# A change to a kernel

A Trainium2 kernel in raw Bass. Each change is traced through the code before it is run; then its result is given, and at the end why.

## The inputs

From the reference program:

~~~python
D_MODEL = 1024
BATCH = 1
SEQ = 512
DEPTH = 2
DEC_BATCH = 1
DEC_SEQ = 32
PAST_LEN = 256
CHUNK = 64
HEAD_DIM = 64
N_HEADS_A = 8
N_HEADS_B = 8
WIDTH_A = N_HEADS_A * HEAD_DIM
WIDTH_B = N_HEADS_B * HEAD_DIM
MIX_WIDTH = WIDTH_A + WIDTH_B
IDX_HEADS = 8
IDX_DIM = 64
TOPK_MAX = 256
Q_BLOCK = 128
N_BUCKETS = 32
T5_MAX_DISTANCE = 128
D_FF = 2816
CONV_WIDTH = 3
EPS = 1e-6
PROJ_SPLITS = (WIDTH_A, WIDTH_A, WIDTH_A, WIDTH_B, WIDTH_B, WIDTH_B, IDX_HEADS * IDX_DIM, IDX_DIM, IDX_HEADS)
PROJ_WIDTH = 3 * WIDTH_A + 3 * WIDTH_B + IDX_HEADS * IDX_DIM + IDX_DIM + IDX_HEADS
kernel_name = "hybrid_stickbreaking_dsa_convffn_step"
_drawn_inputs = setup_inputs
def setup_inputs(seed: int = 0) -> dict:
    key = jax.random.key(seed)
    ks = jax.random.split(key, 20)
    f32 = jnp.float32
    nrm = lambda k, shape, s=1.0: jax.random.normal(k, shape, f32) * s
    return {
        "x_prompt": nrm(ks[0], (BATCH, SEQ, D_MODEL)),
        "x_sample": nrm(ks[1], (DEC_BATCH, DEC_SEQ, D_MODEL)),
        "cache_a_k": nrm(ks[2], (DEPTH, DEC_BATCH, PAST_LEN, N_HEADS_A, HEAD_DIM)),
        "cache_a_v": nrm(ks[3], (DEPTH, DEC_BATCH, PAST_LEN, N_HEADS_A, HEAD_DIM)),
        "cache_b_k": nrm(ks[4], (DEPTH, DEC_BATCH, PAST_LEN, N_HEADS_B, HEAD_DIM)),
        "cache_b_v": nrm(ks[5], (DEPTH, DEC_BATCH, PAST_LEN, N_HEADS_B, HEAD_DIM)),
        "cache_idx_k": nrm(ks[6], (DEPTH, DEC_BATCH, PAST_LEN, IDX_DIM)),
        "state_ffn_conv": nrm(ks[7], (DEPTH, DEC_BATCH, CONV_WIDTH - 1, 2 * D_FF)),
        "rel_bias": nrm(ks[8], (N_BUCKETS, N_HEADS_B), 0.5),
        "norm1": 1.0 + nrm(ks[9], (DEPTH, D_MODEL), 0.01),
        "w_in": nrm(ks[10], (DEPTH, D_MODEL, PROJ_WIDTH), D_MODEL ** -0.5),
        "q_norm": 1.0 + nrm(ks[11], (DEPTH, HEAD_DIM), 0.01),
        "k_norm": 1.0 + nrm(ks[12], (DEPTH, HEAD_DIM), 0.01),
        "w_out": nrm(ks[13], (DEPTH, MIX_WIDTH, D_MODEL), MIX_WIDTH ** -0.5),
        "norm2": 1.0 + nrm(ks[14], (DEPTH, D_MODEL), 0.01),
        "w_up": nrm(ks[15], (DEPTH, D_MODEL, 2 * D_FF), D_MODEL ** -0.5),
        "conv_w": nrm(ks[16], (DEPTH, CONV_WIDTH, 2 * D_FF), CONV_WIDTH ** -0.5),
        "conv_b": nrm(ks[17], (DEPTH, 2 * D_FF), 0.01),
        "w_down": nrm(ks[18], (DEPTH, D_FF, D_MODEL), D_FF ** -0.5),
    }
def setup_inputs(seed=0):
    import zlib
    import numpy as np
    out = dict(_drawn_inputs(seed))
    spreads = {}
    factors = {'q_norm': 8.0, 'k_norm': 6.074, 'norm2': 3.924, 'conv_b': 4.445}
    for name, (base, spread) in spreads.items():
        noise = np.random.default_rng([zlib.crc32(name.encode()), seed]).standard_normal(out[name].shape)
        drawn = base * np.exp(spread * noise) if base else spread * noise
        out[name] = __import__('jax').numpy.asarray(drawn.astype(out[name].dtype))
    for name, factor in factors.items():
        out[name] = (out[name] * factor).astype(out[name].dtype)
    return out
~~~

## The kernel

This version passes the check below. Parts that the changes do not touch are left out, as marked.

~~~python
from contextlib import ExitStack
import math
import numpy as np
import concourse.bass as bass
from concourse import mybir
F32 = mybir.dt.float32
F32R = mybir.dt.float32r
BF16 = mybir.dt.bfloat16
ALU = mybir.AluOpType
ACT = mybir.ActivationFunctionType
P = 128
DM, SEQ, DEPTH, DEC, PAST = 1024, 512, 2, 32, 256
CHUNK, HD, NH, IDX_HEADS = 64, 64, 8, 8
DFF = 2816
EPS = 1e-6
N_BUCKETS, T5_MAX = 32, 128
TOK = SEQ + DEC
HALF = TOK // 2
KT = DM // P
PAIRS = NH // 2
QB = SEQ // P
KS = PAST + DEC
SKB = 3
TOPK_P = min(256, SEQ // 4)
TOPK_S = min(256, (PAST + DEC) // 4)
FT = DFF // P
PARTS = [8, 8, FT - 16]
UFT = 2 * FT
BIG = float(2.0 ** 100)
OUTSIDE = -3.0e38
TAKEN = -3.35e38
TAKEN_MAX = -3.2e38
EARLY = 3
AHEAD = KT - 2
X_CHUNKS = 4
LINE = 640
REL0 = 511
ZCAP = 40.0
COLS = [SEQ - c * P for c in range(QB)]
WOFF = [sum((b + 1) * P for b in range(c)) for c in range(QB + 1)]
def t5_bucket_of(rel):
    half, exact = N_BUCKETS // 2, N_BUCKETS // 4
    base = half if rel > 0 else 0
    n = abs(rel)
    if n < exact:
        return base + n
    large = exact + int(np.float32(np.log(np.float32(n / exact)) / np.float32(math.log(T5_MAX / exact)))
                        * np.float32(half - exact))
    return base + min(large, half - 1)
def constants():
    k, q = np.arange(P)[:, None], np.arange(P)[None, :]
    ident = (k == q)
    f = np.stack([ident, np.ones((P, P)), (k // HD == q // HD)]).astype(np.float32)
    neg = np.stack([-(k >= q).astype(np.float32), -np.ones((P, P))]).astype(np.float32)
    rep = (k % DEC == q % DEC) & (k < DEC)
    b = np.stack([ident, np.where(k >= q, -BIG, 0.0), rep]).astype(np.float32)
    hot = np.zeros((N_BUCKETS, LINE), np.float32)
    for r in range(LINE):
        hot[t5_bucket_of(r - REL0), r] = 1.0
    return f, neg, b, hot
class Events:
    def __init__(self, sem, keys, by=1):
        by_layer = keys if isinstance(keys, dict) else {l: keys for l in range(DEPTH)}
        self.sem = sem
        self.nth = {}
        for l in range(DEPTH):
            for k in by_layer[l]:
                assert (l, k) not in self.nth
                self.nth[(l, k)] = (len(self.nth) + 1) * by
        self.total = len(self.nth) * by
    def at(self, layer, key):
        return self.nth[(layer, key)]
    def last(self, layer, key):
        return self.nth[(layer - 1, key)]
def product(kind, i):
    return [("G", kind, i, 0), ("G", kind, i, 1)]
B_TILES = [(2 * p + e, b) for p in range(PAIRS) for b in range(QB) for e in range(2)] + [("s", 0), ("s", 1)]
# ... lines 78 to 81 left out
    def take():
        half = halves.pop(0)
        if half[3] == 1:
            leave.append(("E", *half[1:3]))
        return [half]
    def left():
        unit = leave.pop(0)
        if unit[1] in ("ak", "bv"):
            turn.append(("T", *unit[1:]))
        return [unit]
    def turned():
        return [turn.pop(0)] if turn else []
# ... lines 94 to 107 left out
def b_phase():
    n = len(B_TILES) // 2
    first, half, after = ({j: [] for j in range(n + 1)} for _ in range(3))
    for q in range(PAIRS - 1):
        p, j = q + 1, QB * q
        k = product("bk", p)
        first[j] += [("BR", j)]
        half[j] += (k[0:1] if q else []) + [("N", "bq", p), ("Y", "bq", p)]
        first[j + 1] += [("M", "bq", p), ("W", "bq", p), ("BR", j + 1)]
        half[j + 1] += [k[1], ("E", "bk", p)]
        after[j + 1] += [("S", "bk", p)]
        first[j + 2] += [("N", "bk", p), ("BR", j + 2), ("Y", "bk", p), ("M", "bk", p), ("W", "bk", p)]
        first[j + 3] += [("T", "bk", p - 1), ("BR", j + 3)]
        if p < PAIRS - 1:
            later = product("bq", p + 1)
            half[j + 2] += [later[0]]
            half[j + 3] += [later[1], ("E", "bq", p + 1)]
            after[j + 3] += [("S", "bq", p + 1)]
    last = QB * (PAIRS - 1)
    value = product("bv", PAIRS - 1)
    half[last - 2] += [value[0]]
    half[last] += [value[1], ("E", "bv", PAIRS - 1)]
    first[last + 1] += [("T", "bk", PAIRS - 1), ("T", "bv", PAIRS - 1)]
    half[last + 2] += [("G", "wo", 0, 0)]
    half[last + 4] += [("G", "wo", 1, 0)]
    for j in range(last, n):
        first[j] += [("BR", j)]
    for j in (0, 4, 4, 8, 8):
        first[j] += [("TOPK", 1)]
    for j in (3, 3, 7, 7):
        after[j] += [("TOPK", 1)]
    for p, j in enumerate((1, 1, 5, 9)):
        after[j] += [("QS", p)]
    for j in range(KT // 2):
        after[(9, 11, 11, 12)[j]] += [("O", j)]
    s = []
    for j in range(n + 1):
        if j < n:
            s += [("BL", j), ("BX", 2 * j), ("BX", 2 * j + 1)]
        s += first[j] + half[j]
        if j >= 2 and B_TILES[2 * j - 4][1] == QB - 1:
            s += [("BV", (j - 2) // QB)]
        if j:
            s += [("BT", 2 * j - 2), ("BT", 2 * j - 1)]
        s += after[j]
    s += [("BV", "s")]
    return s
def layer_steps(l):
    halves = product("ik", 0)
    norm = [("R", 1), ("Y", "R", 1), ("M", "R", 1), ("E", "ik", 0)]
    s = [("LK", "i"), halves[0], halves[1], ("LG",)]
    s += product("iq", 0) + norm if l == 0 else norm + product("iq", 0)
    s += [("E", "iq", 0)] + product("iq", 1) + [("E", "iq", 1), ("kci",), ("LK", "a"), ("T", "ik", 0), ("IDX", 0, 0)]
    for p, unit in enumerate((("iq", 2), ("iq", 3), ("av", 0))):
        halves = product(*unit)
        s += [halves[0], ("IDX", p, 1), halves[1], ("E", *unit), ("IDX", p + 1, 0)]
        if l == 0:
            s += [("tile", h) for h in ((0, 1, 2), (3, 4, 5), (6, 7))[p]]
    halves = product("av", 1)
    s += [("kc", "a"), ("LK", "b"), halves[0], ("IDX", PAIRS - 1, 1), halves[1]]
    s += [("T", "av", 0), ("E", "av", 1), ("TOPK", 1)]
    s += product("av", 2) + [("T", "av", 1), ("E", "av", 2), ("kc", "b"), ("LK", "p"), ("TOPK", 1)]
    s += product("aq", 0) + [("T", "av", 2), ("E", "aq", 0), ("TOPK", 1)] + product("ak", 0) + [("E", "ak", 0), ("TOPK", 1)]
    s += product("av", 3) + [("E", "av", 3), ("par",), ("TOPK", 1)]
    for st in a_phase():
        s.append(st)
        if l == 0 and st[0] == "AX" and st[1] < 2:
            s += [("strip", 2 * st[1]), ("strip", 2 * st[1] + 1)] + [("sbias", 4 * st[1] + i) for i in range(4)]
        if st == ("AP", NH - 1):
            s += [("strip", h) for h in range(NH // 2, NH)]
    s += b_phase()
    s += [("O", j) for j in range(KT // 2, KT)]
    s += [("G", "wo", 0, 1), ("E", "wo", 0), ("X", 2, 0), ("G", "wo", 1, 1), ("E", "wo", 1), ("X", 2, 1)]
    for m in range(2, KT):
        s += product("wo", m) + [("E", "wo", m), ("X", 2, m)]
    f = 0
    for part, n in enumerate(PARTS):
        for j in range(n):
            if f + j == 0:
                s += product("ua", 0) + [("R", 2), ("Y", "R", 2), ("M", "R", 2), ("E", "ua", 0)]
            elif j:
                s += product("ua", f + j) + [("E", "ua", f + j)]
            s += product("ug", f + j) + [("E", "ug", f + j)]
            if j < n - 1:
                s += [("F", f + j)]
        f += n
        last = part == len(PARTS) - 1
        if not last:
            s += product("ua", f) + [("F", f - 1), ("E", "ua", f)]
        else:
            s += [("F", f - 1)]
        down = [product("wd", part * KT + m) for m in range(KT)]
        if last:
            down[0:2] = [[down[0][0], down[1][0], down[0][1]], [down[1][1]]]
        for m in range(KT):
            s += down[m]
            if last and l == DEPTH - 1 and m:
                s += [("YT", m - 1)]
            s += [("E", "wd", part * KT + m)]
            if last and m < AHEAD:
                s += [("X", 1, m)] if l < DEPTH - 1 else []
            if last and m == 2:
                s += [("tail",)]
    return s
def schedule():
    bodies = [layer_steps(l) for l in range(DEPTH)]
    units = [st[1:3] for st in bodies[0] if st[0] == "G" and st[3] == 1]
# ... lines 215 to 222 left out
        for st in body:
# ... lines 224 to 232 left out
    return units, out
def ring_before(i, n, slots, total=None):
    if i >= slots:
        return True, i - slots
    return False, max(j for j in range(n) if j % slots == i % slots)
def trunk(nc, io, out):
    units, steps = schedule()
    NU = len(units)
    unit_no = {u: n for n, u in enumerate(units)}
    RAW, SPLIT = 2, 2
    def of_layers(wanted, name=lambda st: st):
        return {l: [name(st) for at, st in steps if at == l and wanted(st)] for l in range(DEPTH)}
# ... lines 245 to 251 left out
        early = ("G", "iq", 1)
# ... lines 253 to 265 left out
    with ctx:
        def sb(name, shape, dt=F32):
            return ctx.enter_context(nc.sbuf_tensor(name, shape, dt))
        def sem(name):
            return ctx.enter_context(nc.semaphore(name))
# ... lines 271 to 273 left out
        with ExitStack() as early:
            def eb(name, shape, dt=F32):
                return early.enter_context(nc.sbuf_tensor(name, shape, dt))
# ... lines 277 to 279 left out
        with ExitStack() as pro:
            x_nat = pro.enter_context(nc.sbuf_tensor("x_nat", [P, QB, DM], F32))
            xs_nat = pro.enter_context(nc.sbuf_tensor("xs_nat", [DEC, DM], F32))
        act_hi = sb("act_hi", [P, PARTS[0], TOK], F32R)
        act_lo = sb("act_lo", [P, PARTS[0], TOK], F32R)
        strip = sb("strip", [P, NH, SEQ])
        bias_s = sb("bias_s", [P, 2, KS])
        raw = sb("raw", [P, RAW, KT, P])
        w_hi = sb("w_hi", [P, SPLIT, KT, P], F32R)
        w_lo = sb("w_lo", [P, SPLIT, KT, P], F32R)
        q_t = sb("q_t", [P, 2, TOK])
        k_t = sb("k_t", [P, 2, TOK])
        ik_t = sb("ik_t", [P, TOK])
        iks_t = sb("iks_t", [P, KS])
        q_smp = sb("q_smp", [P, PAIRS, 2, DEC])
        ks_t = {"a": sb("ksa_t", [P, PAIRS, KS]), "b": sb("ksb_t", [P, PAIRS, KS])}
        vs_nat = {"a": sb("vsa", [P, SKB, NH * HD]), "b": sb("vsb", [P, SKB, NH * HD])}
        cache = sb("cache", [P, 2, NH * HD])
# ... lines 298 to 306 left out
        with ExitStack() as same:
            work = same.enter_context(nc.sbuf_tensor("work", [P, WOFF[QB]], F32))
# ... lines 309 to 331 left out
        U = TOK + 4
# ... lines 333 to 337 left out
        g_ps = [ctx.enter_context(nc.psum_tensor(f"g_ps{i}", [P, 2, 512], F32)) for i in range(2)]
        a_pair = [ctx.enter_context(nc.psum_tensor(f"a_ps{i}", [P, 2, 512], F32)) for i in range(2)]
        a_ps = [a_pair[i // 2][:, i % 2, :] for i in range(4)]
        slots = g_ps + a_pair
        def gslot(l, key):
            return slots[slot_of[(l, key)]]
        line_dram = nc.dram_tensor("bias_line", (NH, LINE), F32, kind="Internal").ap()
        turns_dram = nc.dram_tensor("bias_turns", (NH, P, LINE), F32, kind="Internal").ap()
        def ev(name, keys, by=1):
            return Events(sem(name), keys, by)
        def loaded_at(n):
            return 16 * (n // RAW + 1)
        loaded = [sem(f"loaded{i}") for i in range(RAW)]
        hi_done = sem("hi_done")
        lo_done = sem("lo_done")
        g_full = ev("g_full", ends)
        g_free = [ev(f"g_free{i}", {l: [key for at, key in slot_uses[i] if at == l] for l in range(DEPTH)}) for i in range(4)]
        par_in = ev("par_in", ["p"], 16 * 5)
        gains_in = ev("gains_in", ["g"], 32)
        cache_in = {k: ev("cache_in_" + k, ["k"], 32 if k == "i" else 16) for k in "abi"}
        vcache_in = {k: ev("vcache_in_" + k, ["v"], 16) for k in "ab"}
        x_keys = of_layers(lambda st: st[0] == "X")
# ... lines 360 to 371 left out
        t_done = ev("t_done", of_layers(lambda st: st[0] == "T"))
        rows_out = ev("rows_out", [("ik",)] + [(n, p) for n in ("ak", "bk") for p in range(PAIRS)], 32)
        v_out = ev("v_out", ["a", "b"], 48)
        ikdup = ev("ikdup", ["i"], 32)
        kc_done = ev("kc_done", ["i", "a", "b"])
        IB = QB + 1
        itiles = [(p, b, e) for p in range(PAIRS) for b in range(1, IB) for e in range(2)]
        def score_of(b):
            if b == QB:
                return score[0:DEC, WOFF[QB] - P:]
            return score[:, WOFF[b] - P:WOFF[b + 1] - P]
# ... lines 383 to 398 left out
        o_out = ev("o_out", [("a", p) for p in range(PAIRS)] + [("a", "s")] + [("b", p) for p in range(PAIRS)] + [("b", "s")])
        btiles = B_TILES
        bl_full = ev("bl_full", btiles)
        b_max = ev("b_max", btiles)
        b_exp = ev("b_exp", btiles)
        b_rcp = ev("b_rcp", list(range(len(btiles) // 2)))
        b_nrm = ev("b_nrm", btiles)
        bt_full = ev("bt_full", btiles)
        bt_out = ev("bt_out", btiles)
        o_hi = ev("o_hi", list(range(KT)))
        o_split = ev("o_split", list(range(KT)))
        c_tap = ev("c_tap", [(n, f) for f in range(FT) for n in ("ua", "ug")])
        c_done = ev("c_done", [(n, f) for f in range(FT) for n in ("ua", "ug")])
        silu = ev("silu", list(range(FT)))
        a_prod = ev("a_prod", list(range(FT)))
        a_hi = ev("a_hi", list(range(FT)))
        a_lo = ev("a_lo", list(range(FT)))
# ... lines 416 to 432 left out
        def gview(l, key, parts=P):
            return gslot(l, key)[0:parts, :, 0:HALF]
        def halves(ap):
            return ap.rearrange("p (a b) -> p a b", a=2)
        def unit_shape(n):
            kind, i = units[n]
            if kind == "ik":
                return KT, HD + IDX_HEADS
            if kind == "wd":
                return PARTS[i // KT], P
            return KT, P
        def unit_source(l, n):
# ... lines 445 to 455 left out
            else:
                W = NH * HD
# ... lines 458 to 463 left out
        def q_slot(kind, p):
            return q_use.index((kind, p)) % 2
        def k_slot(kind, p):
            return k_use.index((kind, p)) % 2
        def swap_of(kind, p):
            return strip[:, NH // 2 + (q_slot(kind, p) if kind == "aq" else 2 + k_slot(kind, p)), :]
        def rows_source(kind, p):
            if kind in ("av", "bv"):
                return (nraw, vb)[p % 2][:]
            return k_t[:, k_slot(kind, p), :]
        def z_view(c):
            bank, off = [(0, 0), (1, 0), (2, 0), (1, COLS[1])][c]
            return a_ps[bank][:, off:off + COLS[c]]
        def w_view(t, c):
            off = [0, 512, 1024, 512 + COLS[1]][c]
            return t[:, off:off + COLS[c]]
        ZB = [(0, 512), (512, 512), (1024, 256)]
        SPLIT_W = [512, COLS[1], 256]
        sp_hi = act_hi[:, PAIRS:KT, :].rearrange("p a b -> p (a b)")
        def relu_of(i):
            return prob[:, i % 4, :]
        def a_wts(h, j):
            o, w = ZB[j]
            if h % 2 == 0:
                return wts[:, o:o + w]
            return prob[:, j, 0:w]
        def bt_bank(i):
            t = btiles[i]
            if t[0] != "s" and t[1] < 2:
                return a_ps[2][:, (i % 2) * 256:(i % 2) * 256 + 256]
            return a_ps[2 + i % 2]
        def pair_weights(w, e, c):
            if w == "b":
                return w_view((wts, work)[e], c)
            bank, off = [(0, 0), (1, 0), (2, 0), (1, COLS[1])][c]
            return a_wts(e, bank)[:, off:off + COLS[c]]
        def prob_f(j):
            return prob[:].rearrange("p a b -> p (a b)")[:, 0:TOK] if j % 2 == 0 else nraw[:]
        def norm_raw(kind):
            return nraw[:] if kind == "bq" else o_t[:, KT - 1, :]
        sq_keys = [st for l, st in steps if st[0] == "S" and l == 0]
        def sq_slot(key):
            return sq[:, sq_keys.index(key) % 2, :]
        def x_high(act, which, j):
            act.activation(prob_f(j), x_t[:, j, :], ACT.Copy, scale=gains[:, which - 1, j:j + 1])
            act.drain()
            act.activation(h_hi[:, j, :], prob_f(j), ACT.Copy).then_inc(xg_done.sem, 1)
        def squares(dve, j):
            part, total = sq[:, 0, :], sq[:, 1, :]
            if j == 0:
                dve.tensor_tensor(total, x_t[:, 0, :], x_t[:, 0, :], ALU.mult)
            else:
                dve.tensor_tensor(part, x_t[:, j, :], x_t[:, j, :], ALU.mult)
                dve.drain()
                dve.tensor_tensor(total, total, part, ALU.add)
            dve.drain()
            if j == KT - 1:
                dve.sem_inc(sqx_done.sem, 1)
        def x_low(pool, j):
            pool.tensor_tensor(h_lo[:, j, :], prob_f(j), h_hi[:, j, :].bitcast(F32), ALU.subtract).then_inc(x_split.sem, 1)
        def norm_width(kind):
            return DM if kind == "R" else HD
        def total_of(l, key):
            return a_pair[0][:, :, 0:HALF] if key[0] == "R" else gview(l, ("N", *key))
        def freed(eng, l, key):
            eng.sem_inc(g_free[slot_of[(l, key)]].sem, 1)
        row_keys = [k for l, k in rows_out.nth if l == 0]
        def prev_rows(eng, l, kind, p):
            i = row_keys.index((kind, p) if kind != "ik" else ("ik",))
            if i:
                eng.wait_ge(rows_out.sem, rows_out.at(l, row_keys[i - 1]))
            else:
                if l:
                    eng.wait_ge(tail_out.sem, tail_out.last(l, "t"))
        def idx_blocks(half):
            return (range(1, 3), range(3, IB))[half]
        def idx_shape(b):
            return (b * P, (b + 1) * P, P) if b < QB else (SEQ, KS, DEC)
        def b_width(t):
            return KS if t[0] == "s" else (t[1] + 1) * P
        o_keys = [k for l, k in o_full.nth if l == 0]
        def o_high(j):
            return act_lo[:, (j + KT // 2) % KT, :]
        def f_place(f):
            part = 0
            while f >= PARTS[part]:
                f -= PARTS[part]
                part += 1
            return part, f
        def v_product(pe, l, w, p):
            if w == "b" or p == 0:
                pe.wait_ge(t_done.sem, t_done.at(l, ("T", w + "v", p if w == "b" else PAIRS - 1)))
            key = o_keys[o_keys.index((w, p)) - 1]
            if o_keys.index((w, p)):
                pe.wait_ge(o_out.sem, o_out.at(l, key))
            for c in range(QB):
                for e in range(2):
                    d = slice(e * HD, (e + 1) * HD)
                    mm = pe.matmul(a_ps[3][d, c * P:SEQ], v_nat[:, c, p * P + e * HD:p * P + (e + 1) * HD], pair_weights(w, e, c),
                                   start=(c == 0), stop=(c == QB - 1), skip_group_check=True)
            mm.then_inc(o_full.sem, 1)
        def sample_values(pe, w, at):
            for p in range(PAIRS):
                for kb in range(SKB):
                    r = P if kb < 2 else DEC
                    for e in range(2):
                        o = at(p, kb) + e * DEC
                        mm = pe.matmul(a_ps[3][e * HD:(e + 1) * HD, p * DEC:(p + 1) * DEC], vs_nat[w][0:r, kb, p * P + e * HD:p * P + (e + 1) * HD],
                                       wts[0:r, o:o + DEC], start=(kb == 0), stop=(kb == SKB - 1), skip_group_check=True)
            return mm
        def user_done(eng, l, kind, p):
            def w(e, key):
                eng.wait_ge(e.sem, e.at(l, key))
# ... lines 577 to 588 left out
        def q_free(eng, l, kind, p):
            same, m = ring_before(q_use.index((kind, p)), len(q_use), 2)
            if same or l:
                user_done(eng, l if same else l - 1, *q_use[m])
        def k_free(eng, l, kind, p):
            same, m = ring_before(k_use.index((kind, p)), len(k_use), 2)
            if same or l:
                user_done(eng, l if same else l - 1, *k_use[m])
        def topk_rounds(dve, l):
            prompt = [(P, score_of(b), excl[:, WOFF[b]:WOFF[b + 1]]) for b in range(1, QB)]
            sample = [(DEC, score_of(QB), excl_s[:])]
            if l:
                dve.wait_ge(bl_full.sem, bl_full.last(l, ("s", 1)))
            for b in range(1, QB):
                dve.memset(score_of(b)[0:CHUNK, b * P + CHUNK:(b + 1) * P], OUTSIDE)
# ... lines 604 to 619 left out
        def o_evac(dve, l, w, h):
            dve.wait_ge(o_full.sem, o_full.at(l, (w, h)))
            if (w, h) == ("a", 0):
                if l:
                    dve.wait_ge(g_full.sem, g_full.last(l, ("G", "wd", 3 * KT - 1)))
            t0 = 0 if w == "a" else PAIRS
            if h == "s":
                dve.tensor_copy(o_t[:, t0:t0 + PAIRS, SEQ:TOK], a_ps[3][:, 0:PAIRS * DEC].rearrange("p (t q) -> p t q", t=PAIRS))
            else:
                dve.tensor_copy(o_t[:, t0 + h, 0:SEQ], a_ps[3])
            dve.drain()
            dve.sem_inc(o_out.sem, 1)
        block = ctx.enter_context(nc.Block())
        @block.sync
        def _(sp):
# ... lines 635 to 645 left out
            for l, st in steps:
# ... lines 647 to 683 left out
                    sp.wait_ge(xg_done.sem, xg_done.at(l, ("X", 1, KT - 1)))
# ... lines 685 to 688 left out
                elif k == "LK":
# ... lines 690 to 708 left out
                    if l:
                        sp.wait_ge(o_out.sem, o_out.last(l, (w, "s")))
                    src = io["cache_a_v" if w == "a" else "cache_b_v"][l][0].rearrange("(t p) h d -> p t (h d)", p=P)
                    sp.dma_start(vs_nat[w][:, 0:2, :], src).then_inc(vcache_in[w].sem, 16)
                elif k == "E" and st[1] == "ik":
                    sp.wait_ge(e_done.sem, e_done.at(l, st))
                    sp.dma_start(ik_t[HD:P, :], ik_t[0:HD, :]).then_inc(ikdup.sem, 16)
                    sp.dma_start(iks_t[HD:P, PAST:KS], ik_t[0:HD, SEQ:TOK]).then_inc(ikdup.sem, 16)
                elif k == "G" and st[1] in ("aq", "ak") and st[3] == 1:
                    kind, p = st[1], st[2]
                    sp.wait_ge(e_done.sem, e_done.at(l, ("E", kind, p)))
# ... lines 720 to 727 left out
                elif k == "T":
# ... lines 729 to 737 left out
                    elif p == PAIRS - 1:
                        for t in range(2):
                            sp.dma_start(out["p_" + kind][l].rearrange("(t p) d -> p t d", p=P)[:, 2 * t:2 * t + 2, :], v_nat[:, 2 * t:2 * t + 2, :]).then_inc(v_out.sem, 16)
                        sp.dma_start(out["s_" + kind][l], vs_nat[kind[0]][0:DEC, 2, :]).then_inc(v_out.sem, 16)
                elif k == "tail":
                    sp.wait_ge(tail_nat_done.sem, tail_nat_done.at(l, "t"))
# ... lines 744 to 750 left out
        def _(act):
            act.wait_ge(pro_in, 112)
            act.wait_ge(pro_full, 1)
            act.activation(cache[0:NH, :, :].rearrange("p a b -> p (a b)")[:, 0:LINE].rearrange("p (a b) -> p a b", a=2),
                           g_ps[0][0:NH, :, 0:LINE // 2], ACT.Copy).then_inc(pro_bias, 1)
            act.wait_ge(pro_set, 1)
            act.preload_act_table_set("natural_log_exp_and_others")
            for l, st in steps:
                k = st[0]
                if k == "C":
                    n = st[1]
                    kt, c = unit_shape(n % NU)
                    act.wait_ge(loaded[n % RAW], loaded_at(n))
                    if n >= SPLIT:
                        before = n - SPLIT
                        act.wait_ge(g_full.sem, g_full.at(before // NU, ("G", *units[before % NU])))
                    act.activation(w_hi[:, n % SPLIT, 0:kt, 0:c], raw[:, n % RAW, 0:kt, 0:c], ACT.Copy).then_inc(hi_done, 1)
                elif k == "X":
                    _, which, j = st
                    i = x_order.index((l, st))
                    if which == 1 and l == 0:
                        act.wait_ge(pro_free, j + 1)
                    elif which == 1:
# ... lines 774 to 776 left out
                        act.wait_ge(g_full.sem, g_full.last(l, ("G", "ug", FT - 1)))
                    else:
                        act.wait_ge(gains_in.sem, gains_in.at(l, "g"))
                        act.wait_ge(x_new.sem, x_new.at(l, ("wo", j)))
                        act.wait_ge(g_full.sem, g_full.at(l, ("G", "bk", PAIRS - 1)))
                    if i >= 2:
# ... lines 783 to 785 left out
                    act.wait_ge(e_done.sem, e_done.at(l, ("E", st[1], st[2])))
# ... lines 787 to 800 left out
                elif k == "T":
# ... lines 802 to 804 left out
                    if kind in ("av", "bv"):
                        cols = slice(p * P, (p + 1) * P)
                        if p == 0 and kind == "av":
                            if l:
                                act.wait_ge(g_full.sem, g_full.last(l, ("G", "wd", 3 * KT - 1)))
                            if l:
                                act.wait_ge(v_out.sem, v_out.last(l, "b"))
                        if kind == "bv":
                            act.wait_ge(o_full.sem, o_full.at(l, ("a", p)))
                            act.wait_ge(v_out.sem, v_out.at(l, "a"))
                        act.activation(v_nat[:, :, cols], g[:, 0, :].rearrange("p (t c) -> p t c", t=QB), ACT.Copy)
                        if p == 0:
# ... lines 817 to 853 left out
                elif k == "AP":
                    h = st[1]
                    for j in (1, 2, 0):
                        o, w = ZB[j][0], SPLIT_W[j]
                        act.wait_ge(a_sp.sem, a_sp.at(l, (h, j)))
                        if h == 0 and j == 1:
                            if l:
                                act.wait_ge(g_full.sem, g_full.last(l, ("G", "wd", 3 * KT - 1)))
                        act.activation(sp_hi[:, o:o + w], work[:, o:o + w], ACT.Copy).then_inc(s_hi.sem, 1)
                elif k == "AX":
                    h = st[1]
# ... lines 865 to 890 left out
                elif k == "BT":
# ... lines 892 to 895 left out
                    if t[0] == "s":
                        act.activation(wts[:, t[1] * 384:t[1] * 384 + 256], src[:, 0:256], ACT.Copy)
                        act.activation(wts[0:DEC, t[1] * 384 + 256:t[1] * 384 + 384], src[0:DEC, 256:384], ACT.Copy).then_inc(bt_out.sem, 1)
                    else:
                        b = t[1]
# ... lines 901 to 903 left out
                        ins = act.activation(dst, src[:, 0:n * P].rearrange("p (c q) -> p c q", q=P), ACT.Copy)
                        if b == QB - 1:
                            ins = act.activation(w_view(dest, b), src[:, b * P:(b + 1) * P], ACT.Copy)
                        ins.then_inc(bt_out.sem, 1)
                elif k == "O":
                    j = st[1]
                    act.wait_ge(o_out.sem, o_out.at(l, ("a" if j < PAIRS else "b", "s")))
                    if j == 0:
                        act.wait_ge(tk_done.sem, tk_done.at(l, "s"))
                    if j == PAIRS:
                        act.wait_ge(v_out.sem, v_out.at(l, "b"))
                    act.activation(o_high(j), o_t[:, j, :], ACT.Copy).then_inc(o_hi.sem, 1)
                elif k == "QS":
                    pair = st[1]
                    act.wait_ge(r_done.sem, r_done.at(l, ("bq", pair)))
                    act.wait_ge(o_full.sem, o_full.at(l, ("a", "s")))
                    for e in range(2):
                        r = slice(e * HD, (e + 1) * HD)
                        act.activation(q_smp[r, pair, e, :], q_t[r, q_slot("bq", pair), SEQ:TOK], ACT.Copy)
# ... lines 923 to 935 left out
                elif k == "F":
# ... lines 937 to 946 left out
                    if j == 0:
                        if part:
                            act.wait_ge(g_full.sem, g_full.at(l, ("G", "wd", part * KT - 1)))
                        else:
                            act.wait_ge(g_full.sem, g_full.at(l, ("G", "wo", KT - 1)))
                    for lo, src in ((0, cbuf["ua"][:, 0:SEQ]), (SEQ, cbuf["ua"][:, SEQ + 2:U - 2])):
                        ins = act.activation(act_hi[:, j, lo:lo + (SEQ if lo == 0 else DEC)], src, ACT.Copy)
# ... lines 954 to 973 left out
        def _(pe):
# ... lines 975 to 987 left out
            for l, st in steps:
                k = st[0]
                if st[:3] in used:
                    g = gslot(l, st[:3])
                    if not (k == "G" and st[3] == 1):
# ... lines 993 to 998 left out
                        elif slot == 3 and first:
                            pe.wait_ge(o_out.sem, o_out.at(l, ("b", "s")))
                            pe.wait_ge(bt_out.sem, bt_out.at(l, ("s", 1)))
                        elif slot == 3 and turn == 0:
                            pe.wait_ge(pro_free, KT)
                        elif turn:
                            pe.wait_ge(g_free[slot].sem, g_free[slot].at(*mine[turn - 1]))
                if k == "G":
                    n = unit_no[(st[1], st[2])]
                    kind, i = units[n]
                    kt, c = unit_shape(n)
                    s = (l * NU + n) % SPLIT
                    if st[3] == 0:
                        pe.wait_ge(lo_done, l * NU + n + 1)
                    for j in range(st[3] * kt // 2, (st[3] + 1) * kt // 2):
                        xh, xl = h_hi[:, j, :], h_lo[:, j, :]
                        if kind == "ik":
                            pe.wait_ge(x_split.sem, x_split.at(l, ("X", 1, j)))
                        if (kind, i) == ("ua", 0):
                            pe.wait_ge(x_split.sem, x_split.at(l, ("X", 2, j)))
                        if kind == "wd":
                            xh, xl = act_hi[:, j, :], act_lo[:, j, :]
                            if i % KT == 0:
                                pe.wait_ge(a_lo.sem, a_lo.at(l, sum(PARTS[:i // KT]) + j))
                        if kind == "wo":
                            xh, xl = o_high(j), act_hi[:, j, :]
                            if i < 2:
                                pe.wait_ge(o_split.sem, o_split.at(l, j))
                        for a in range(2):
                            mov = slice(a * HALF, (a + 1) * HALF)
                            pe.matmul(g[0:c, a, 0:HALF], w_hi[:, s, j, 0:c], xh[:, mov], start=(j == 0), stop=False)
                            pe.matmul(g[0:c, a, 0:HALF], w_hi[:, s, j, 0:c], xl[:, mov], start=False, stop=False)
                        for a in range(2):
                            mov = slice(a * HALF, (a + 1) * HALF)
                            mm = pe.matmul(g[0:c, a, 0:HALF], w_lo[:, s, j, 0:c], xh[:, mov], start=False, stop=(j == kt - 1))
                    if st[3] == 1:
                        mm.then_inc(g_full.sem, 1)
                elif k == "par":
                    pe.wait_ge(par_in.sem, par_in.at(l, "p"))
                    for i in range(6):
                        mm = pe.transpose(g[:, 0, i * UFT:(i + 1) * UFT], par_nat[:, i, :], ident[0:UFT, 0:UFT])
                    mm.then_inc(g_full.sem, 1)
                elif k == "kc":
                    pe.wait_ge(cache_in[st[1]].sem, cache_in[st[1]].at(l, "k"))
# ... lines 1043 to 1068 left out
                elif k == "T":
# ... lines 1070 to 1073 left out
                        pe.wait_ge(e_done.sem, e_done.at(l, ("E", kind, p)))
                    c = HD + IDX_HEADS if kind == "ik" else P
                    src = rows_source(kind, p)[0:c]
                    for t in range(QB):
                        pe.transpose(g[:, 0, t * P:t * P + c], src[:, t * P:(t + 1) * P], ident[0:c, 0:c])
                    pe.transpose(g[0:DEC, 1, 0:c], src[:, SEQ:TOK], ident[0:c, 0:c]).then_inc(g_full.sem, 1)
                elif k == "tail":
                    pe.wait_ge(a_hi.sem, a_hi.at(l, FT - 1))
# ... lines 1082 to 1084 left out
                elif k == "IDX":
                    p = st[1]
                    pe.wait_ge(e_done.sem, e_done.at(l, ("E", "iq", p)))
                    if st[1:] == (0, 0):
                        pe.wait_ge(ikdup.sem, ikdup.at(l, "i"))
                        pe.wait_ge(kc_done.sem, kc_done.at(l, "i"))
                        if l:
                            pe.wait_ge(o_out.sem, o_out.last(l, ("b", "s")))
                        pe.wait_ge(v_done.sem, v_done.at(l, ("R", 1)))
                        if l:
                            pe.wait_ge(g_free[3].sem, g_free[3].last(l, slot_last[(3, l - 1)]))
                        else:
                            pe.wait_ge(g_free[3].sem, g_free[3].at(l, ("G", "iq", 1)))
                    for b in idx_blocks(st[2]):
                        q0, w, nq = idx_shape(b)
                        for e in range(2):
# ... lines 1101 to 1104 left out
                            keys = ik_t[r, 0:w] if b < QB else iks_t[r, 0:w]
                            pe.matmul(a_ps[i % 4][0:nq, 0:w], q_t[r, q_slot("iq", p), q0:q0 + nq], keys, start=True, stop=True).then_inc(i_full.sem, 1)
                elif k == "AZ":
                    h = st[1]
                    p, e = divmod(h, 2)
                    pe.wait_ge(e_done.sem, e_done.at(l, ("E", "ak", p)))
# ... lines 1111 to 1244 left out
        def _(dve):
# ... lines 1246 to 1257 left out
            for l, st in steps:
# ... lines 1259 to 1332 left out
                    dve.wait_ge(g_full.sem, g_full.at(l, ("G", kind, p)))
# ... lines 1334 to 1350 left out
                            dve.wait_ge(x_split.sem, x_split.at(l, ("X", 1, KT - 1)))
# ... lines 1352 to 1355 left out
                        dve.tensor_tensor(halves(dst), gview(l, ("G", kind, p), c), halves(rstd[0:c, :]), ALU.mult)
# ... lines 1357 to 1359 left out
                            dve.tensor_tensor(halves(ik_t[0:HD, :]), gview(l, ("G", kind, p), HD), halves(rstd[0:HD, :]), ALU.mult)
# ... lines 1361 to 1367 left out
                            dve.wait_ge(sq_done.sem, sq_done.at(l, sq_keys[sq_keys.index(("S", kind, p)) - 1]))
# ... lines 1369 to 1419 left out
                                    dve.wait_ge(g_full.sem, g_full.last(l, ("G", "wd", 3 * KT - 1)))
# ... lines 1421 to 1431 left out
                elif k == "AZ":
# ... lines 1433 to 1439 left out
                    for j in (1, 2, 0):
                        o, w = ZB[j]
                        dve.tensor_scalar(work[:, o:o + w], a_ps[j][:, 0:w], ZCAP, None, ALU.min).then_inc(a_min.sem, 1)
                elif k == "AP":
                    h = st[1]
# ... lines 1445 to 1448 left out
                    dve.wait_ge(s_hi.sem, s_hi.at(l, (h, 0)))
                    dve.tensor_tensor(sp_lo[:, 0:SPLIT_W[0]], work[:, 0:SPLIT_W[0]], sp_hi[:, 0:SPLIT_W[0]].bitcast(F32), ALU.subtract).then_inc(s_lo0.sem, 1)
                elif k == "ASZ":
                    dve.wait_ge(az_full.sem, az_full.at(l, "s"))
                    dve.wait_ge(as_full.sem, as_full.at(l, NH - 1))
                    views = ((P, 0, 512, a_ps[0]), (DEC, 512, 256, a_ps[1]))
                    for j, (r, o, w, z) in enumerate(views):
                        dve.tensor_scalar(work[0:r, o:o + w], z[0:r, 0:w], ZCAP, None, ALU.min).then_inc(a_min.sem, 1)
                elif k == "ASP":
                    views = ((P, 0, 512, a_ps[0]), (DEC, 512, 256, a_ps[1]))
# ... lines 1459 to 1465 left out
                elif k == "BL":
# ... lines 1467 to 1470 left out
                    for i in (2 * st[1], 2 * st[1] + 1):
                        t = btiles[i]
                        w = b_width(t)
                        dve.wait_ge(bl_full.sem, bl_full.at(l, t))
                        if i >= 4:
                            dve.wait_ge(bt_full.sem, bt_full.at(l, btiles[i - 4]))
                        else:
                            dve.wait_ge(x_split.sem, x_split.at(l, ("X", 1, KT - 1)))
# ... lines 1479 to 1482 left out
                        dve.drain()
                        dve.tensor_scalar(stat[:, i % 4, 1:2], stat[:, i % 4, 0:1], -1.0, None, ALU.mult).then_inc(b_max.sem, 1)
                elif k == "BR":
                    j = st[1]
# ... lines 1487 to 1489 left out
                elif k == "BV":
                    o_evac(dve, l, "b", st[1])
                elif k == "O":
                    j = st[1]
                    dve.wait_ge(o_hi.sem, o_hi.at(l, j))
                    dve.tensor_tensor(act_hi[:, j, :], o_t[:, j, :], o_high(j).bitcast(F32), ALU.subtract).then_inc(o_split.sem, 1)
        @block.gpsimd
        def _(pool):
            for l, st in steps:
                k = st[0]
                if k == "C":
                    n = st[1]
                    kt, c = unit_shape(n % NU)
                    pool.wait_ge(hi_done, n + 1)
                    s = n % SPLIT
                    pool.tensor_tensor(w_lo[:, s, 0:kt, 0:c], raw[:, n % RAW, 0:kt, 0:c], w_hi[:, s, 0:kt, 0:c].bitcast(F32), ALU.subtract).then_inc(lo_done, 1)
                elif k == "X":
                    pool.wait_ge(xg_done.sem, xg_done.at(l, st))
                    x_low(pool, st[2])
                elif k == "AP":
                    h = st[1]
                    for j in (1, 2):
                        o, w = ZB[j][0], SPLIT_W[j]
                        pool.wait_ge(s_hi.sem, s_hi.at(l, (h, j)))
                        pool.tensor_tensor(sp_lo[:, o:o + w], work[:, o:o + w], sp_hi[:, o:o + w].bitcast(F32), ALU.subtract).then_inc(s_lo.sem, 1)
                elif k == "BR":
                    pool.wait_ge(b_rcp.sem, b_rcp.at(l, st[1]))
                    for i in (2 * st[1], 2 * st[1] + 1):
                        w = b_width(btiles[i])
                        pool.tensor_scalar(prob[:, i % 4, 0:w], prob[:, i % 4, 0:w], stat[:, i % 4, 3:4], 1.0, ALU.mult, ALU.mult).then_inc(b_nrm.sem, 1)
_OUT = [("y_p", (1, SEQ, DM)), ("y_s", (1, DEC, DM)),
        ("p_ak", (DEPTH, 1, SEQ, NH, HD)), ("p_av", (DEPTH, 1, SEQ, NH, HD)),
# ... lines 1522 to 1526 left out
def kernel(**inputs):
# ... lines 1528 to 1539 left out
    for name, a in data.items():
        arrays["in_" + name] = a
        io[name] = nc.dram_tensor("in_" + name, a.shape, mybir.dt.from_np(a.dtype), kind="ExternalInput").ap()
    out = {}
    for name, shape in _OUT:
        ap = nc.dram_tensor("out_" + name, shape, F32, kind="ExternalOutput").ap()
# ... lines 1546 to 1556 left out
~~~

## The check

Each version is built for the chip and then run in the instruction-level simulator with its race detector on. The run must end, and the outputs must be finite and agree with the reference within bounds. A version can fail by a data race, a semaphore race, a deadlock, NaN or inf, wrong values, a read of memory that it has not written, or a refusal by the build. The simulator fills memory that was never written with NaN and refuses most reads of bytes that still belong to an earlier tile.

## Change 1, to the kernel above

~~~diff
--- before.py
+++ after.py
@@ -129,7 +129,8 @@
     half[last] += [value[1], ("E", "bv", PAIRS - 1)]
     first[last + 1] += [("T", "bk", PAIRS - 1), ("T", "bv", PAIRS - 1)]
     half[last + 2] += [("G", "wo", 0, 0)]
-    half[last + 4] += [("G", "wo", 1, 0)]
+    half[last + 4] += [("G", "wo", 1, 0)] + [("OP", j) for j in range(KT // 2, KT - 1)]
+    after[last + 4] += [("C1", "wo", 2), ("C1", "wo", 3), ("WP", 0, KT // 2), ("WP", 0, KT // 2 + 1)]
     for j in range(last, n):
         first[j] += [("BR", j)]
     for j in (0, 4, 4, 8, 8):
@@ -150,7 +151,7 @@
         if j:
             s += [("BT", 2 * j - 2), ("BT", 2 * j - 1)]
         s += after[j]
-    s += [("BV", "s")]
+    s += [("WP", 0, KT - 2), ("OP", KT - 1), ("BV", "s"), ("OS",), ("WP", 0, KT - 1)] + [("WP", 1, j) for j in range(KT // 2, KT // 2 + 2)]
     return s
 def layer_steps(l):
     halves = product("ik", 0)
@@ -176,8 +177,7 @@
         if st == ("AP", NH - 1):
             s += [("strip", h) for h in range(NH // 2, NH)]
     s += b_phase()
-    s += [("O", j) for j in range(KT // 2, KT)]
-    s += [("G", "wo", 0, 1), ("E", "wo", 0), ("X", 2, 0), ("G", "wo", 1, 1), ("E", "wo", 1), ("X", 2, 1)]
+    s += [("G", "wo", 0, 1), ("E", "wo", 0), ("X", 2, 0)] + [("WP", 1, j) for j in range(KT // 2 + 2, KT)] + [("G", "wo", 1, 1), ("E", "wo", 1), ("X", 2, 1)]
     for m in range(2, KT):
         s += product("wo", m) + [("E", "wo", m), ("X", 2, m)]
     f = 0
@@ -287,8 +287,10 @@
         raw = sb("raw", [P, RAW, KT, P])
         w_hi = sb("w_hi", [P, SPLIT, KT, P], F32R)
         w_lo = sb("w_lo", [P, SPLIT, KT, P], F32R)
-        q_t = sb("q_t", [P, 2, TOK])
-        k_t = sb("k_t", [P, 2, TOK])
+        with ExitStack() as slots_qk:
+            q_t = slots_qk.enter_context(nc.sbuf_tensor("q_t", [P, 2, TOK], F32))
+            k_t = slots_qk.enter_context(nc.sbuf_tensor("k_t", [P, 2, TOK], F32))
+        qk_hi = sb("qk_hi", [P, 4, TOK], F32R)
         ik_t = sb("ik_t", [P, TOK])
         iks_t = sb("iks_t", [P, KS])
         q_smp = sb("q_smp", [P, PAIRS, 2, DEC])
@@ -350,6 +352,10 @@
         loaded = [sem(f"loaded{i}") for i in range(RAW)]
         hi_done = sem("hi_done")
         lo_done = sem("lo_done")
+        halved = [("wo", 2), ("wo", 3)]
+        hi_half = ev("hi_half", halved)
+        lo_half = ev("lo_half", halved)
+        wo_half = ev("wo_half", [0, 1])
         g_full = ev("g_full", ends)
         g_free = [ev(f"g_free{i}", {l: [key for at, key in slot_uses[i] if at == l] for l in range(DEPTH)}) for i in range(4)]
         par_in = ev("par_in", ["p"], 16 * 5)
@@ -405,8 +411,12 @@
         b_nrm = ev("b_nrm", btiles)
         bt_full = ev("bt_full", btiles)
         bt_out = ev("bt_out", btiles)
-        o_hi = ev("o_hi", list(range(KT)))
-        o_split = ev("o_split", list(range(KT)))
+        o_hi = ev("o_hi", list(range(KT // 2)))
+        o_split = ev("o_split", list(range(KT // 2)))
+        op_hi = ev("op_hi", list(range(KT // 2, KT)))
+        op_split = ev("op_split", list(range(KT // 2, KT)))
+        os_hi = ev("os_hi", ["s"])
+        os_split = ev("os_split", ["s"])
         c_tap = ev("c_tap", [(n, f) for f in range(FT) for n in ("ua", "ug")])
         c_done = ev("c_done", [(n, f) for f in range(FT) for n in ("ua", "ug")])
         silu = ev("silu", list(range(FT)))
@@ -543,7 +553,18 @@
             return KS if t[0] == "s" else (t[1] + 1) * P
         o_keys = [k for l, k in o_full.nth if l == 0]
         def o_high(j):
-            return act_lo[:, (j + KT // 2) % KT, :]
+            if j < KT // 2:
+                return act_lo[:, j + KT // 2, :]
+            return qk_hi[:, j - KT // 2, :]
+        def o_smp(t):
+            return t[:, KT // 2:KT, SEQ:TOK]
+        def late_tiles(n):
+            kt = unit_shape(n % NU)[0]
+            return kt // 2 if units[n % NU] in halved else 0
+        def w_part(t, ring, n, half):
+            kt, c = unit_shape(n % NU)
+            ks = slice(0, kt // 2) if half else slice(late_tiles(n), kt)
+            return t[:, n % ring, ks, 0:c]
         def f_place(f):
             part = 0
             while f >= PARTS[part]:
@@ -764,7 +785,12 @@
                     if n >= SPLIT:
                         before = n - SPLIT
                         act.wait_ge(g_full.sem, g_full.at(before // NU, ("G", *units[before % NU])))
-                    act.activation(w_hi[:, n % SPLIT, 0:kt, 0:c], raw[:, n % RAW, 0:kt, 0:c], ACT.Copy).then_inc(hi_done, 1)
+                    act.activation(w_part(w_hi, SPLIT, n, False), w_part(raw, RAW, n, False), ACT.Copy).then_inc(hi_done, 1)
+                elif k == "C1":
+                    n = l * NU + unit_no[st[1:]]
+                    act.wait_ge(loaded[n % RAW], loaded_at(n))
+                    act.wait_ge(wo_half.sem, wo_half.at(l, st[2] - SPLIT))
+                    act.activation(w_part(w_hi, SPLIT, n, True), w_part(raw, RAW, n, True), ACT.Copy).then_inc(hi_half.sem, 1)
                 elif k == "X":
                     _, which, j = st
                     i = x_order.index((l, st))
@@ -907,12 +933,18 @@
                         ins.then_inc(bt_out.sem, 1)
                 elif k == "O":
                     j = st[1]
-                    act.wait_ge(o_out.sem, o_out.at(l, ("a" if j < PAIRS else "b", "s")))
+                    act.wait_ge(o_out.sem, o_out.at(l, ("a", "s")))
                     if j == 0:
                         act.wait_ge(tk_done.sem, tk_done.at(l, "s"))
-                    if j == PAIRS:
-                        act.wait_ge(v_out.sem, v_out.at(l, "b"))
                     act.activation(o_high(j), o_t[:, j, :], ACT.Copy).then_inc(o_hi.sem, 1)
+                elif k == "OP":
+                    j = st[1]
+                    act.wait_ge(o_out.sem, o_out.at(l, ("b", j - PAIRS)))
+                    act.wait_ge(bl_full.sem, bl_full.at(l, (NH - 1, QB - 1)))
+                    act.activation(o_high(j)[:, 0:SEQ], o_t[:, j, 0:SEQ], ACT.Copy).then_inc(op_hi.sem, 1)
+                elif k == "OS":
+                    act.wait_ge(o_out.sem, o_out.at(l, ("b", "s")))
+                    act.activation(qk_hi[:, :, SEQ:TOK], o_smp(o_t), ACT.Copy).then_inc(os_hi.sem, 1)
                 elif k == "QS":
                     pair = st[1]
                     act.wait_ge(r_done.sem, r_done.at(l, ("bq", pair)))
@@ -1008,8 +1040,13 @@
                     kind, i = units[n]
                     kt, c = unit_shape(n)
                     s = (l * NU + n) % SPLIT
-                    if st[3] == 0:
+                    if st[3] == 0 and (kind, i) in halved:
+                        pe.wait_ge(lo_half.sem, lo_half.at(l, (kind, i)))
+                    elif st[3] == 0 or (kind, i) in halved:
                         pe.wait_ge(lo_done, l * NU + n + 1)
+                    early = kind == "wo" and i < 2
+                    if early and st[3] == 1:
+                        pe.wait_ge(os_split.sem, os_split.at(l, "s"))
                     for j in range(st[3] * kt // 2, (st[3] + 1) * kt // 2):
                         xh, xl = h_hi[:, j, :], h_lo[:, j, :]
                         if kind == "ik":
@@ -1022,17 +1059,29 @@
                                 pe.wait_ge(a_lo.sem, a_lo.at(l, sum(PARTS[:i // KT]) + j))
                         if kind == "wo":
                             xh, xl = o_high(j), act_hi[:, j, :]
-                            if i < 2:
+                            if i < 2 and j < KT // 2:
                                 pe.wait_ge(o_split.sem, o_split.at(l, j))
-                        for a in range(2):
+                        sides = (1,) if early and st[3] == 1 else (0, 1)
+                        for a in sides:
                             mov = slice(a * HALF, (a + 1) * HALF)
                             pe.matmul(g[0:c, a, 0:HALF], w_hi[:, s, j, 0:c], xh[:, mov], start=(j == 0), stop=False)
                             pe.matmul(g[0:c, a, 0:HALF], w_hi[:, s, j, 0:c], xl[:, mov], start=False, stop=False)
-                        for a in range(2):
+                        for a in sides:
                             mov = slice(a * HALF, (a + 1) * HALF)
                             mm = pe.matmul(g[0:c, a, 0:HALF], w_lo[:, s, j, 0:c], xh[:, mov], start=False, stop=(j == kt - 1))
                     if st[3] == 1:
                         mm.then_inc(g_full.sem, 1)
+                    elif early:
+                        mm.then_inc(wo_half.sem, 1)
+                elif k == "WP":
+                    i, j = st[1], st[2]
+                    s = (l * NU + unit_no[("wo", i)]) % SPLIT
+                    z = gslot(l, ("G", "wo", i))[:, 0, 0:HALF]
+                    xh, xl = o_high(j)[:, 0:HALF], act_hi[:, j, 0:HALF]
+                    pe.wait_ge(op_split.sem, op_split.at(l, j))
+                    pe.matmul(z, w_hi[:, s, j, 0:P], xh, start=False, stop=False)
+                    pe.matmul(z, w_hi[:, s, j, 0:P], xl, start=False, stop=False)
+                    pe.matmul(z, w_lo[:, s, j, 0:P], xh, start=False, stop=(j == KT - 1))
                 elif k == "par":
                     pe.wait_ge(par_in.sem, par_in.at(l, "p"))
                     for i in range(6):
@@ -1493,6 +1542,13 @@
                     j = st[1]
                     dve.wait_ge(o_hi.sem, o_hi.at(l, j))
                     dve.tensor_tensor(act_hi[:, j, :], o_t[:, j, :], o_high(j).bitcast(F32), ALU.subtract).then_inc(o_split.sem, 1)
+                elif k == "OP":
+                    j = st[1]
+                    dve.wait_ge(op_hi.sem, op_hi.at(l, j))
+                    dve.tensor_tensor(act_hi[:, j, 0:SEQ], o_t[:, j, 0:SEQ], o_high(j)[:, 0:SEQ].bitcast(F32), ALU.subtract).then_inc(op_split.sem, 1)
+                elif k == "OS":
+                    dve.wait_ge(os_hi.sem, os_hi.at(l, "s"))
+                    dve.tensor_tensor(o_smp(act_hi), o_smp(o_t), qk_hi[:, :, SEQ:TOK].bitcast(F32), ALU.subtract).then_inc(os_split.sem, 1)
         @block.gpsimd
         def _(pool):
             for l, st in steps:
@@ -1502,7 +1558,11 @@
                     kt, c = unit_shape(n % NU)
                     pool.wait_ge(hi_done, n + 1)
                     s = n % SPLIT
-                    pool.tensor_tensor(w_lo[:, s, 0:kt, 0:c], raw[:, n % RAW, 0:kt, 0:c], w_hi[:, s, 0:kt, 0:c].bitcast(F32), ALU.subtract).then_inc(lo_done, 1)
+                    pool.tensor_tensor(w_part(w_lo, SPLIT, n, False), w_part(raw, RAW, n, False), w_part(w_hi, SPLIT, n, False).bitcast(F32), ALU.subtract).then_inc(lo_done, 1)
+                elif k == "C1":
+                    n = l * NU + unit_no[st[1:]]
+                    pool.wait_ge(hi_half.sem, hi_half.at(l, st[1:]))
+                    pool.tensor_tensor(w_part(w_lo, SPLIT, n, True), w_part(raw, RAW, n, True), w_part(w_hi, SPLIT, n, True).bitcast(F32), ALU.subtract).then_inc(lo_half.sem, 1)
                 elif k == "X":
                     pool.wait_ge(xg_done.sem, xg_done.at(l, st))
                     x_low(pool, st[2])
~~~

### Trace

1. The diff, hunk by hunk.
 - `b_phase`: adds OP 4..6, C1 and WP steps at trip 16, and WP, OP 7, OS after the loop.
 - `layer_steps`: drops O 4..7; the rest of WP for `wo` 1 goes before its second half.
 - Buffers: `q_t`, `k_t` sit in a stack closed at once; `qk_hi` [P,4,544] F32R follows.
 - Semaphores: `hi_half`, `lo_half`, `wo_half`, `op_*`, `os_*`; `o_hi` and `o_split` keep four keys per layer.
 - `o_high(j)` for j≥4 moves from `act_lo[:, 0:4]` to `qk_hi`; `w_part` splits weight tiles.
 - ACT: C narrowed, C1, OP, OS new; in O, `if j == PAIRS: act.wait_ge(v_out.sem, v_out.at(l, "b"))` goes away.
 - PE: half waits, `sides`, WP. DVE and GpSimd: the matching subtracts.

2. Space: `q_t` and `k_t` take 2·2·544·4 = 8704 bytes per partition, and `qk_hi` takes 4·544·4 = 8704. With the stack closed, `qk_hi` lies on them: slots 0,1 on `q_t`, 2,3 on `k_t`. No growth follows.

3. Are readers of `q_t` and `k_t` finished when OP 4 writes? `B_TILES` has 34 entries, so n = 17 and last = 12. OP 4..6 run at trip 16 and wait `bl_full.at(l, (NH - 1, QB - 1))`, tile 31, scored in trip 15. T bk 3 is at trip 13, earlier on PE, and the Trainium skill's TensorE page says matmuls complete in program order. `QS` 3 at trip 9 is earlier on ACT itself, and O 3 at trip 12 follows it there: DVE waits its `o_hi` and PE waits its `o_split` at trip 14, before tile 31, so the `bl_full` wait brings its completion back to ACT. The sample tiles of trip 16 use the copies in `q_smp` and `ksb_t`. How `ksb_t` is filled is in left-out lines. In the next layer, E iq 0 rewrites `q_t` after `g_full` of its own G, later on PE than every `wo` matmul that reads `qk_hi`. Closed on the printed lines.

4. Sources of OP. BV q runs at trip 4q+5: 5, 9, 13, 17. OP 4,5,6 need `o_out` b 0,1,2, which precede trip 16. OP 7 needs b 3, from trip 17, and stands after it. Could ACT block there? BT 30 and 31 come after OP 4..6 in trip 16 and before BV 3, so no cycle forms. OP reads columns 0:512 while BV s writes 512:544, so they are disjoint. OS waits `o_out` b s.

5. PSUM sums. G wo 0 half 0 covers j=0..3 for both banks, with `start` only at j=0. WP adds j=4..7 into bank side 0, columns 0:272, all prompt columns that `op_split` covers. The late half uses `sides` (1,), columns 272:544, after `os_split`; DVE finishes every OP before OS. So each j contributes once to each side, and `stop` falls on j=7 in both. The `g_full` increment is on the last matmul, with the WPs before it in order. For `wo` 1, WP 4,5 come before G wo 0 half 1 and WP 6,7 before its own half 1. Sums are complete.

6. Weight halves. C1 for wo 2 rewrites tiles 0..3 in the slot of wo 0. It waits `wo_half` key 0, attached to the last matmul of half 0, which reads j=0..3 last. WP reads only j≥4. C for wo 2 writes tiles 4..7 after `g_full` of wo 0. PE half 0 of wo 2 waits `lo_half`; half 1 waits `lo_done`. Can C1 hang? `wo_half` 1 needs G wo 1 half 0, which needs `lo_done` of wo 1 and `o_split` 3 (trip 12), both earlier. The placing of C is in `schedule`, partly left out; a C that waits wo 0 cannot stand before OP 7, but nothing printed says that it does. Raw reuse depends on the same lines.

7. Counts: `op_hi` and `op_split` go 4,5,6,7; `wo_half` 0,1; C1 keys `("wo", 2)`, `("wo", 3)` in order. Each semaphore is incremented by one engine. No ambiguity there.

8. `act_hi[:, 4:8]`, which OP's DVE side writes, held `sp_hi`. Its readers belong to the A phase, and `o_out` b 0 comes after those matmuls on PE. That closes.

9. Now the removed wait. O with j == 4 used to write `act_lo[:, 0]` and waited `v_out` "b" first. What lies there? Its definition is in left-out lines, but the use tells: ACT's T of `av` 0 writes `v_nat` only after `g_full` of the last `wd`, which reads `act_hi` and `act_lo`, so `v_nat` shares bytes with one of those. `act_hi[:, 4:8]` is `sp_hi`, and `act_hi[:, 0:4]` is written by O 0..3 from trip 9 on, before BV has finished with `v_nat`. O 0..3 write `act_lo[:, 4:8]` equally early. `v_nat` is 4·512 = 2048 elements, and `act_lo[:, 0:4]` has 2176. So it lies in `act_lo[:, 0:4]`, the place the wait guarded.

10. `v_out` "b" counts the three 16s of the DMAs issued by sync at T bv 3, trip 13, two of which read `v_nat`. Who writes those bytes next in this layer? No longer O; it is F, whose low part goes to `act_lo[:, j, :]` (`xh, xl = act_hi[:, j, :], act_lo[:, j, :]`, awaited by `a_lo`). GpSimd has no F step, so another engine writes it in left-out lines. Printed F waits on `g_full` of `("G", "wo", KT - 1)`. That covers PE's reads of `v_nat`, not the DMAs'. Does anything else carry `v_out` "b" there? The other printed wait for it is T av 0 of the next layer, `v_out.last(l, "b")`, too late. The chain O 4 → `o_hi` → `o_split` → wo → F used to carry it; OP waits only `o_out` and `bl_full`.

11. Does time or queue order save it? The DMAs finish well before F by the clock, but the Trainium skill's DMA page says that the completion semaphore is the ordering a kernel has, and no printed wait links it to F. A wait hidden in F's left-out DVE lines would close it; the earlier code would not have needed one.

12. Weighing: sums, counts, order and the `qk_hi` overlay hold. The standing fault is F's write of `act_lo[:, 0:4]` against the output DMAs reading `v_nat`, now unordered in layer 0 and again in layer 1. The detector is expected to report a data race, with some doubt because the F lines and the placing of `v_nat` are unprinted.

Verdict before the run: it fails with a data race (chance of passing: 32 in 100).

### Result

The version passed the check. It also gave the right result on a Trainium2 chip.

## Why change 1 passed

A near version failed with a data race:

~~~text
RaceCondition: Single-core race (core 0)
WRITE(act_lo) without proper synchronization with prior op READ(v_nat) that updates v_out to 64, but this WRITE only waited on v_out >= 48. The prior op is SDMA packets on HWDGE queue of SP (qSPDynamicHW) engines 0,1,2,3,4,5,6,7,8,9,10,11,12,13,14,15 (#121 on engine 0).
Prior Instruction I-264 :  SP DMACopy wait:S[t_done]>=17 out=[dt.float32@out_p_bv_set:[[512, 128], [65536, 2], [1, 512]]] in=[dt.float32@v_nat_set:[[2048, 128], [512, 2], [1, 512]]] queue=qSPDynamicHW mode=Copy oob_is_err=True cce_op=AluOpType.bypass single_packet=False ant_dge_precooked=True  update:S[v_out]+=16
[cut]
~~~

From that version to this one:

~~~diff
--- before.py
+++ after.py
@@ -288,6 +288,8 @@
         w_hi = sb("w_hi", [P, SPLIT, KT, P], F32R)
         w_lo = sb("w_lo", [P, SPLIT, KT, P], F32R)
-        q_t = sb("q_t", [P, 2, TOK])
-        k_t = sb("k_t", [P, 2, TOK])
+        with ExitStack() as slots_qk:
+            q_t = slots_qk.enter_context(nc.sbuf_tensor("q_t", [P, 2, TOK], F32))
+            k_t = slots_qk.enter_context(nc.sbuf_tensor("k_t", [P, 2, TOK], F32))
+        qk_hi = sb("qk_hi", [P, 4, TOK], F32R)
         ik_t = sb("ik_t", [P, TOK])
         iks_t = sb("iks_t", [P, KS])
@@ -552,7 +554,9 @@
         o_keys = [k for l, k in o_full.nth if l == 0]
         def o_high(j):
-            return act_lo[:, (j + KT // 2) % KT, :]
-        def o_smp(t, high):
-            return act_lo[:, 0:KT // 2, SEQ:TOK] if high else t[:, KT // 2:KT, SEQ:TOK]
+            if j < KT // 2:
+                return act_lo[:, j + KT // 2, :]
+            return qk_hi[:, j - KT // 2, :]
+        def o_smp(t):
+            return t[:, KT // 2:KT, SEQ:TOK]
         def late_tiles(n):
             kt = unit_shape(n % NU)[0]
@@ -937,8 +941,9 @@
                     j = st[1]
                     act.wait_ge(o_out.sem, o_out.at(l, ("b", j - PAIRS)))
+                    act.wait_ge(bl_full.sem, bl_full.at(l, (NH - 1, QB - 1)))
                     act.activation(o_high(j)[:, 0:SEQ], o_t[:, j, 0:SEQ], ACT.Copy).then_inc(op_hi.sem, 1)
                 elif k == "OS":
                     act.wait_ge(o_out.sem, o_out.at(l, ("b", "s")))
-                    act.activation(o_smp(None, True), o_smp(o_t, False), ACT.Copy).then_inc(os_hi.sem, 1)
+                    act.activation(qk_hi[:, :, SEQ:TOK], o_smp(o_t), ACT.Copy).then_inc(os_hi.sem, 1)
                 elif k == "QS":
                     pair = st[1]
@@ -1541,10 +1546,8 @@
                     j = st[1]
                     dve.wait_ge(op_hi.sem, op_hi.at(l, j))
-                    if j == PAIRS:
-                        dve.wait_ge(v_out.sem, v_out.at(l, "b"))
                     dve.tensor_tensor(act_hi[:, j, 0:SEQ], o_t[:, j, 0:SEQ], o_high(j)[:, 0:SEQ].bitcast(F32), ALU.subtract).then_inc(op_split.sem, 1)
                 elif k == "OS":
                     dve.wait_ge(os_hi.sem, os_hi.at(l, "s"))
-                    dve.tensor_tensor(o_smp(act_hi, False), o_smp(o_t, False), o_smp(None, True).bitcast(F32), ALU.subtract).then_inc(os_split.sem, 1)
+                    dve.tensor_tensor(o_smp(act_hi), o_smp(o_t), qk_hi[:, :, SEQ:TOK].bitcast(F32), ALU.subtract).then_inc(os_split.sem, 1)
         @block.gpsimd
         def _(pool):
~~~

The riskiest move is the home of the late high parts. They need four tiles of 544 columns, and the old place, `act_lo[:, 0:4]`, shares bytes with `v_nat`, which sync is still storing. Here `o_high(j)` returns `qk_hi[:, j - KT // 2, :]` for j from 4, so OP and OS leave `act_lo` alone. `qk_hi` lies on the closed `q_t` and `k_t`; `act.wait_ge(bl_full.sem, bl_full.at(l, (NH - 1, QB - 1)))` holds ACT until tile 31, the last score that reads them, and the sample tiles use `q_smp`.

The near version wrote `act_lo` from ACT, but only DVE's subtract waited for `v_out` "b". The message shows it: the store of `v_nat` to `out_p_bv` raises `v_out` to 64, while the `act_lo` write had only 48, the whole of "a". It does not print the writer; OP 4 on ACT is the likely one. In the kernel before the change O 4 itself waited for "b". The rule, from the message: a write must be ordered after the DMA that reads those bytes.

F writes `act_lo[:, 0:4]` later. What orders that is not printed; later weight loads, awaited through `loaded`, are a likely link.

The trace in hindsight. Steps 10 and 11 went wrong. "no printed wait links it to F" was taken for no ordering, with F's lines unprinted. Step 11 looked only for a wait on `v_out`. The DMA page also says that a semaphore increment lands only after every earlier write from that SDMA engine, across its queues; only a later DMA on fewer engines tells nothing about the rest. Between T bv 3 and F come many weight loads; those of `wo` 4..7 are awaited by `act.wait_ge(loaded[n % RAW], loaded_at(n))` and reach F through C, `lo_done`, the `wo` matmuls and `g_full`. If they are issued from SP after the store over all 16 engines, as is likely, they carry the order. The page's rule about dependent DMAs did not exclude it.

Step 9 was right: the message confirms that `v_nat` and `act_lo` share bytes. Steps 2, 3 and 4 closed the move to `qk_hi` correctly, and step 12 then let an unproved gap outweigh them.

To carry over. When a change moves a write off a buffer and drops the wait that guarded it, check that the wait's own bytes moved too, then trace later writers of the old bytes through every semaphore chain, later DMA completions on the same queue and engines included, before calling them unordered.
